# A change to a kernel

A Trainium2 kernel in Tile. Each change is traced through the code before it is run; then its result is given, and at the end why.

## The inputs

From the reference program:

~~~python
D_MODEL = 1024
BATCH = 1
SEQ = 256
DEPTH = 1
CHUNK = 64
Q_BLOCK = 128
HG_HEADS = 8
HG_DK = 128
HG_DV = D_MODEL // HG_HEADS
HG_KW = HG_HEADS * HG_DK
HG_VW = HG_HEADS * HG_DV
FOX_HEADS = 8
FOX_DH = 128
FOX_W = FOX_HEADS * FOX_DH
MEM_LEN = 256
MEM_HEADS = 4
MEM_DH = D_MODEL // MEM_HEADS
D_FF = 2816
N_BRANCH = 2
EPS = 1e-6
IN_SPLITS = [HG_KW, HG_KW, HG_VW, HG_VW, FOX_W, FOX_W, FOX_W, FOX_HEADS, N_BRANCH * D_MODEL]
IN_COLS = sum(IN_SPLITS)
IN_OFFSETS = list(np.cumsum(IN_SPLITS)[:-1])
kernel_name = "hgrn2_fox_macaron_sandwich_hybrid"
_drawn_inputs = setup_inputs
def setup_inputs(seed: int = 0) -> dict:
    key = jax.random.key(seed)
    ks = iter(jax.random.split(key, 40))
    f32 = jnp.float32
    def w(shape, fan_in):
        return jax.random.normal(next(ks), shape, f32) * (fan_in ** -0.5)
    def gain(shape):
        return 1.0 + 0.05 * jax.random.normal(next(ks), shape, f32)
    L, D = DEPTH, D_MODEL
    return {
        "x": jax.random.normal(next(ks), (BATCH, SEQ, D), f32),
        "mem": jax.random.normal(next(ks), (BATCH, MEM_LEN, D), f32),
        "ffn1_pre_g": gain((L, D)),
        "ffn1_w_in": w((L, D, 2 * D_FF), D),
        "ffn1_w_down": w((L, D_FF, D), D_FF),
        "ffn1_post_g": gain((L, D)),
        "mix_pre_g": gain((L, D)),
        "w_in": w((L, D, IN_COLS), D),
        "hg_lb_logits": 0.5 * jax.random.normal(next(ks), (L + 1, HG_HEADS, HG_DK), f32),
        "hg_norm_g": gain((L, HG_VW)),
        "fox_f_bias": 1.0 + 0.5 * jax.random.normal(next(ks), (L, FOX_HEADS), f32),
        "w_branch_a": w((L, HG_VW, D), HG_VW),
        "w_branch_b": w((L, FOX_W, D), FOX_W),
        "b_gate": 0.02 * jax.random.normal(next(ks), (L, N_BRANCH * D), f32),
        "w_out": w((L, D, D), D),
        "mix_post_g": gain((L, D)),
        "mem_pre_g": gain((L, D)),
        "mem_kv_g": gain((L, D)),
        "w_mq": w((L, D, D), D),
        "w_mkv": w((L, D, 2 * D), D),
        "w_mo": w((L, D, D), D),
        "mem_post_g": gain((L, D)),
        "ffn2_pre_g": gain((L, D)),
        "ffn2_w_in": w((L, D, 2 * D_FF), D),
        "ffn2_w_down": w((L, D_FF, D), D_FF),
        "ffn2_post_g": gain((L, D)),
    }
def setup_inputs(seed=0):
    import zlib
    import numpy as np
    out = dict(_drawn_inputs(seed))
    spreads = {}
    factors = {'b_gate': 8.0, 'ffn2_pre_g': 2.951, 'ffn2_post_g': 4.199}
    for name, (base, spread) in spreads.items():
        noise = np.random.default_rng([zlib.crc32(name.encode()), seed]).standard_normal(out[name].shape)
        drawn = base * np.exp(spread * noise) if base else spread * noise
        out[name] = __import__('jax').numpy.asarray(drawn.astype(out[name].dtype))
    for name, factor in factors.items():
        out[name] = (out[name] * factor).astype(out[name].dtype)
    return out
~~~

## The kernel

This version passes the check below. Parts that the changes do not touch are left out, as marked.

~~~python
import math
from contextlib import ExitStack, contextmanager
import concourse.bass as bass
import concourse.tile as tile
from concourse import mybir
from concourse.masks import make_identity
from concourse._compat import with_exitstack
F32 = mybir.dt.float32
F32R = mybir.dt.float32r
I32 = mybir.dt.int32
AF = mybir.ActivationFunctionType
ALU = mybir.AluOpType
AX = mybir.AxisListType
P = 128
D = 1024
T = 256
KB = D // P
D_FF = 2816
FC = 256
GF = 344
NFF = D_FF // FC
EPS = 1e-6
SC_RSTD = 0.375
BIG = 1e30
LEVELS = (0, 1, 2, 4, 8, 16, 32)
STAG = 3
L_ACT = 21
L_F1 = 24
L_IA = 36
L_WO = 28
L_MK = 108
L_MO = 21
L_F2 = 44
L_OA = 20
F_T = (8, 26)
F_O = (27, 42)
L_Y = 16
M_O = (24, 36)
R_AT = (18, 52, 86, 120, 160, 206, 252, 298, 344)
WARM = 8
X_AT = 11
QUADS = (4, 7)
_ORDER = [
    ("f1_in", 4 * NFF), ("f1_dn", 2 * NFF),
    ("q_a", 8), ("f_a", 8), ("i_a", 8), ("q_b", 8), ("k_b", 8), ("v_b", 8),
    ("gates", 16), ("br_a", 8), ("br_b", 8), ("w_out", 8),
    ("mk", 8), ("mv", 8), ("mq", 8), ("mo", 8),
    ("f2_in", 4 * NFF), ("f2_dn", 2 * NFF),
]
_AT = {}
_n = 0
for _name, _cnt in _ORDER:
    _AT[_name] = _n
    _n += _cnt
N_UNITS = _n
@with_exitstack
def block_kernel(ctx: ExitStack, tc: tile.TileContext, wts, head_in, gf_in, x_in, mem_in, memT_in, cols, rows, fbias, masks, out):
    nc = tc.nc
    V, S, G, PE = nc.vector, nc.scalar, nc.gpsimd, nc.tensor
    cp = ctx.enter_context(tc.tile_pool(name="consts", bufs=1))
    wp = ctx.enter_context(tc.tile_pool(name="weights", bufs=4))
    mp = ctx.enter_context(tc.tile_pool(name="data", bufs=21))
    sp = ctx.enter_context(tc.tile_pool(name="small", bufs=8))
    dp = ctx.enter_context(tc.tile_pool(name="dram", bufs=1, space=bass.MemoryType.DRAM))
    pp = ctx.enter_context(tc.tile_pool(name="psum", bufs=2, space=bass.MemoryType.PSUM))
    log = []
    def MM(*args, **kw):
        log.append(PE.matmul(*args, **kw).ins)
    @contextmanager
    def after(i):
        with tc.high_priority(), tc.issue_after(log[min(i, len(log) - 1)]):
            yield
    count = [0]
    def nm(s):
        count[0] += 1
        return f"{s}_{count[0]}"
    def m4(shape, dt=F32, n="m"):
        return mp.tile(shape, dt, tag="m4", name=nm(n))
    def s1(n=1, dt=F32, name="s"):
        return sp.tile([P, n], dt, tag=f"s{n}", name=nm(name), bufs=16)
    def acc():
        return pp.tile([P, 512], F32, tag="acc", name=nm("acc"), bufs=4)
    def mm():
        return pp.tile([P, 512], F32, tag="mm", name=nm("mm"), bufs=2)
    def trp():
        return pp.tile([P, 512], F32, tag="tr", name=nm("tr"), bufs=2)
    cache = {}
    loads = []
    def parts_of():
        return [wp.tile([P, D], F32R, tag=t, name=nm(t), bufs=8) for t in ("hi", "lo")]
    def load_split(src, n=512):
        raw = wp.tile([P, D], F32, tag="raw", name=nm("raw"), bufs=4)
        hi, lo = parts_of()
        r, h, l = raw, hi, lo
        if n < 512:
            r, h, l = (p.rearrange("p (k n) -> p k n", k=2)[:, :, :n] for p in (raw, hi, lo))
        loads.append(nc.sync.dma_start(r, src).ins)
        S.copy(h, r)
        V.tensor_tensor(out=l, in0=r, in1=h.bitcast(F32), op=ALU.subtract)
        return hi, lo
    def unit(name, i):
        u = _AT[name] + i
        if u not in cache:
            cache[u] = load_split(wts[u - 4])
        return cache[u]
    def chunk(name, c):
        return [unit(name, 4 * c + i) for i in range(4)]
    def blk(units, kb, n=512):
        hi, lo = units[kb // 2]
        o = (kb % 2) * 512
        return hi[:, o : o + n], lo[:, o : o + n]
    def split(hi, lo, src):
        S.copy(hi, src)
        V.tensor_tensor(out=lo, in0=src, in1=hi.bitcast(F32), op=ALU.subtract)
    class Pair:
        def __init__(self, n=2):
            self.h, self.l = [], []
            for _ in range(n):
                self.more()
        def more(self):
            self.h.append(m4([P, 4, T], F32R, "hT"))
            self.l.append(m4([P, 4, T], F32R, "lT"))
        def hi(self, kb, a=0, b=T):
            return self.h[kb // 4][:, kb % 4, a:b]
        def lo(self, kb, a=0, b=T):
            return self.l[kb // 4][:, kb % 4, a:b]
    def proj_tok(ps, X, units, h, n=512):
        a, b = h * P, h * P + P
        for kb in range(KB):
            wh, wl = blk(units, kb, n)
            MM(ps, X.hi(kb, a, b), wh, start=(kb == 0), stop=False)
            MM(ps, X.hi(kb, a, b), wl, start=False, stop=False)
            MM(ps, X.lo(kb, a, b), wh, start=False, stop=(kb == KB - 1))
    def proj_col(ps, X, units, cb):
        a, b = cb * P, cb * P + P
        for kb in range(KB):
            wh, wl = blk(units, kb)
            MM(ps, wh[:, a:b], X.hi(kb), start=(kb == 0), stop=False)
            MM(ps, wh[:, a:b], X.lo(kb), start=False, stop=False)
            MM(ps, wl[:, a:b], X.hi(kb), start=False, stop=(kb == KB - 1))
    def proj_col2(X, units, cbs):
        ps = mm()
        for j, cb in enumerate(cbs):
            proj_col(ps[:, j * T : (j + 1) * T], X, units, cb)
        return ps.rearrange("p (c t) -> p c t", c=2)
    def bc(a, shape, dim):
        return a.unsqueeze(dim).to_broadcast(shape)
    ones = cp.tile([P, P], F32, name="ones")
    V.memset(ones, 1.0)
    ident = cp.tile([P, P], F32, name="ident")
    make_identity(nc, ident)
    warm = s1(name="warm")
    xs = cp.tile([P, 2, D], F32, name="xs")
    cols_s = cp.tile([P, 64], F32, name="cols_s")
    fb_s = cp.tile([8, 1], F32, name="fb_s")
    masks_s = cp.tile([P, len(LEVELS), 64], I32, name="masks_s")
    junk = cp.tile([P, 512], F32, name="junk")
    G_F1, G_MIX, G_MEM, G_KV, G_F2, G_HG, C_LB = 0, 8, 16, 24, 32, 40, 48
    def rstd_of(s, scaled=True):
        v = s1(name="v")
        V.tensor_scalar(out=v, in0=s[:, 0:1], scalar1=s[:, 1:2], scalar2=D * EPS, op0=ALU.add, op1=ALU.add)
        y = s1(name="y")
        V.tensor_scalar(out=y.bitcast(I32), in0=v.bitcast(I32), scalar1=-0.5, scalar2=1597463007.0, op0=ALU.mult, op1=ALU.add)
        t = s1(name="t")
        V.scalar_tensor_tensor(out=t, in0=v, scalar=y, in1=y, op0=ALU.mult, op1=ALU.mult)
        z = s1(name="y")
        V.scalar_tensor_tensor(out=z, in0=t, scalar=3.0, in1=y, op0=ALU.subtract, op1=ALU.mult)
        t = s1(name="t")
        V.scalar_tensor_tensor(out=t, in0=v, scalar=z, in1=z, op0=ALU.mult, op1=ALU.mult)
        w = s1(name="t")
        V.scalar_tensor_tensor(out=w, in0=t, scalar=40.0 / 3.0, in1=t, op0=ALU.subtract, op1=ALU.mult)
        y = s1(name="y")
        V.scalar_tensor_tensor(out=y, in0=w, scalar=80.0, in1=z, op0=ALU.add, op1=ALU.mult)
        if not scaled:
            return y
        r = s1(name="rstd")
        V.tensor_scalar(out=r, in0=y, scalar1=-SC_RSTD, scalar2=None, op0=ALU.mult)
        return r
    def ssq(dst, src):
        S.activation(junk[:, : src.shape[-1]], src, AF.Square, accum_out=dst)
    def rstd_x(src):
        s = s1(2, name="ss2")
        for j in range(2):
            ssq(s[:, j : j + 1], src[j])
        return rstd_of(s)
    def x_halves(h):
        return [xs[:, h, 0:512], xs[:, h, 512:]]
    def row_of(r2):
        ps = trp()
        for h in range(2):
            dg = sp.tile([P, P], F32, tag="diag", name=nm("diag"), bufs=2)
            V.tensor_scalar(out=dg, in0=ident, scalar1=r2[h], scalar2=None, op0=ALU.mult)
            MM(ps[:, h * P : (h + 1) * P], ones, dg, start=True, stop=True)
        row = sp.tile([P, T], F32, tag="row", name=nm("row"), bufs=2)
        S.copy(row, ps[:, :T])
        return row
    def gain_split(X, kb, src, g, a=0, b=T, first=False):
        gs = cols_s[:, g + kb : g + kb + 1] if isinstance(g, int) else g
        if first:
            V.tensor_scalar(out=X.hi(kb, a, b), in0=src, scalar1=gs, scalar2=None, op0=ALU.mult)
        else:
            S.activation(X.hi(kb, a, b), src, AF.Copy, scale=gs)
        V.scalar_tensor_tensor(out=X.lo(kb, a, b), in0=src, scalar=gs, in1=X.hi(kb, a, b).bitcast(F32), op0=ALU.mult, op1=ALU.subtract)
    def mixed(X, r):
        row = row_of(r)
        full = [m4([P, 4, T], n="full") for _ in range(2)]
        for f, xh, xl in zip(full, X.h, X.l):
            G.tensor_tensor(out=f, in0=xh.bitcast(F32), in1=xl.bitcast(F32), op=ALU.add)
            G.tensor_tensor(out=f, in0=f, in1=bc(row, [P, 4, T], 1), op=ALU.mult)
        N = Pair()
        for q in range(2):
            split(N.h[q], N.l[q], full[q])
        sums = [m4([P, 2, 4, P], n="sums") for _ in range(2)]
        s1_, s2_, s3_, s4_ = (t[:, i] for t in sums for i in range(2))
        def form(o, x, y, op):
            for q in range(2):
                G.tensor_tensor(out=o[:, 2 * q : 2 * q + 2], in0=x(q), in1=y(q), op=op)
        def of(t):
            return lambda q: t[:, 2 * q : 2 * q + 2]
        def block(h, j):
            return lambda q: full[q][:, :, h * P : h * P + P].rearrange("p (k e) t -> p k e t", e=2)[:, :, j]
        form(s1_, block(1, 0), block(1, 1), ALU.subtract)
        form(s2_, of(s1_), block(0, 0), ALU.subtract)
        form(s3_, block(0, 0), block(1, 0), ALU.subtract)
        form(s4_, block(0, 1), of(s2_), ALU.add)
        out = []
        for t in sums:
            hi, lo = m4([P, 2, 4, P], F32R, "sh"), m4([P, 2, 4, P], F32R, "sl")
            split(hi, lo, t)
            out += [(hi[:, i], lo[:, i]) for i in range(2)]
        return N, out
    def to_T(X, src, h, g, qs=(0, 1)):
        for q in qs:
            ps = trp()
            for j in range(4):
                kb = 4 * q + j
                PE.transpose(ps[:, j * P : (j + 1) * P], src(kb), ident)
            for j in range(4):
                gain_split(X, 4 * q + j, ps[:, j * P : (j + 1) * P], g, h * P, h * P + P)
    def x_blocks(h):
        return lambda kb: xs[:, h, kb * P : (kb + 1) * P]
    def score_psum():
        return [p[:, a * T : (a + 1) * T] for p in (acc(), acc()) for a in range(2)]
    def load_row(i):
        r = m4([P, D], n="grow")
        nc.sync.dma_start(r, rows[i].partition_broadcast(P))
        return r
    def post(ps, h, grow, factor=1.0, store=False):
        s = s1(2, name="ss2")
        ts = []
        for j in range(2):
            ssq(s[:, j : j + 1], ps[j])
            t = sp.tile([P, 512], F32, tag="z2", name=nm("post"), bufs=3)
            V.scalar_tensor_tensor(out=t, in0=ps[j], scalar=-factor * SC_RSTD, in1=grow[:, j * 512 : (j + 1) * 512], op0=ALU.mult, op1=ALU.mult)
            ts.append(t)
        r = rstd_of(s, scaled=False)
        for j, (t, xh) in enumerate(zip(ts, x_halves(h))):
            V.scalar_tensor_tensor(out=xh, in0=t, scalar=r, in1=xh, op0=ALU.mult, op1=ALU.add)
            if store:
                nc.sync.dma_start(out[h * P : (h + 1) * P, j * 512 : (j + 1) * 512], xh)
    def post_last(ps, h, grow, factor):
        s = s1(2, name="ss2")
        ts = []
        for j in range(2):
            ssq(s[:, j : j + 1], ps[j])
            if j == 0:
                sums = s1(name="v")
                V.tensor_scalar(out=sums, in0=s[:, 0:1], scalar1=D * EPS, scalar2=None, op0=ALU.add)
            else:
                y = s1(name="y")
                S.activation(y, s[:, 1:2], AF.Sqrt, bias=sums)
                v = s1(name="v")
                V.tensor_tensor(out=v, in0=s[:, 1:2], in1=sums, op=ALU.add)
            t = sp.tile([P, 512], F32, tag="z2", name=nm("post"), bufs=3)
            V.scalar_tensor_tensor(out=t, in0=ps[j], scalar=-factor * 16.0, in1=grow[:, j * 512 : (j + 1) * 512], op0=ALU.mult, op1=ALU.mult)
            ts.append(t)
        z = s1(name="y")
        V.reciprocal(z, y)
        t = s1(name="t")
        V.scalar_tensor_tensor(out=t, in0=v, scalar=z, in1=z, op0=ALU.mult, op1=ALU.mult)
        r = s1(name="y")
        V.scalar_tensor_tensor(out=r, in0=t, scalar=3.0, in1=z, op0=ALU.subtract, op1=ALU.mult)
        for eng, a, b, queue in ((G, 512, 768, nc.scalar), (V, 0, 512, nc.sync), (V, 768, 1024, nc.sync)):
            xh = xs[:, h, a:b]
            t = ts[a // 512][:, a % 512 : a % 512 + b - a]
            if eng is G:
                S.activation(t, t, AF.Copy, scale=r)
                G.tensor_tensor(out=xh, in0=t, in1=xh, op=ALU.add)
            else:
                V.scalar_tensor_tensor(out=xh, in0=t, scalar=r, in1=xh, op0=ALU.mult, op1=ALU.add)
            queue.dma_start(out[h * P : (h + 1) * P, a:b], xh)
    def ffn(w_in, w_dn, X, r2, n_tok, i_row, first_half, second_half=None):
        acts = {}
        late = []
        ats = {}
        def flush(n):
            if late:
                c = late.pop(0)
                tr = trp()
                trv = tr.rearrange("p (j t) -> p j t", j=2)
                with after(n):
                    for h in range(2):
                        for j in range(2):
                            PE.transpose(trv[:, j, h * P : (h + 1) * P], ats[c, h][:, j * P : (j + 1) * P], ident)
                    split(acts[c][:, 0], acts[c][:, 1], trv)
        mix = []
        def act_evac(ps, c, h):
            sg = sp.tile([P, FC], F32, tag="c1", name=nm("sg"), bufs=7)
            if mix:
                silu = S.activation(sg, ps[:, :FC], AF.Silu)
            else:
                silu = S.activation(sg, ps[:, :FC], AF.Silu, scale=r2[h])
            if c == NFF - 1 and h == 1 and not first_half:
                with tc.issue_after(silu.ins):
                    S.activation(warm, ones[:, 0:1], AF.Sqrt)
            a = sp.tile([P, FC], F32, tag="c1", name=nm("at"), bufs=7)
            if mix:
                V.tensor_tensor(out=a, in0=ps[:, FC:], in1=sg, op=ALU.mult)
            else:
                V.scalar_tensor_tensor(out=a, in0=ps[:, FC:], scalar=r2[h], in1=sg, op0=ALU.mult, op1=ALU.mult)
            ats[c, h] = a
            if (c, 1 - h) in ats:
                late.append(c)
        def quad(c, n_down):
            N, ((s1h, s1l), (s2h, s2l), (s3h, s3l), (s4h, s4l)) = mix[0]
            for k in (c, c + 1):
                acts[k] = m4([P, 2, 2, T], F32R, "act")
            def two(src):
                hi, lo = (p.rearrange("p (i n) -> p i n", i=2) for p in parts_of())
                split(hi, lo, src)
                return [(hi[:, i], lo[:, i]) for i in range(2)]
            B11, B21, T1, wide, ones_, sums = [], [], [], [], [], []
            for q in range(2):
                W = wp.tile([P, 2, 2, 512], F32, tag="wide", name=nm("wide"), bufs=2)
                A, E = m4([P, 2, 512], n="ta"), m4([P, 2, 512], n="te")
                for i in range(2):
                    u = _AT[w_in] + 4 * c + 2 * q + i
                    raw = wp.tile([P, D], F32, tag="raw", name=nm("raw"), bufs=4)
                    loads.append(nc.sync.dma_start(raw, wts[u - 4]).ins)
                    loads.append(nc.sync.dma_start(W[:, i].rearrange("p j n -> p (j n)"), wts[u]).ins)
                    hi, lo = parts_of()
                    split(hi, lo, raw)
                    B11.append((hi[:, :512], lo[:, :512]))
                    B21.append((hi[:, 512:], lo[:, 512:]))
                    G.tensor_tensor(out=A[:, i], in0=raw[:, :512], in1=W[:, i, 0], op=ALU.add)
                    G.tensor_tensor(out=E[:, i], in0=raw[:, 512:], in1=W[:, i, 1], op=ALU.add)
                wide.append(W)
                ones_.append((A, E))
            for A, E in ones_:
                T1 += two(A)
            def X(h, j):
                hs = slice(h * P, h * P + P)
                return lambda i: (N.hi(2 * i + j)[:, hs], N.lo(2 * i + j)[:, hs])
            def F(h, l):
                return lambda i: (h[:, i], l[:, i])
            def prod(ps, A, B, i, start, stop=False):
                (ah, al), (bh, bl) = A(i), B[i]
                MM(ps, ah, bh, start=start and i == 0, stop=False, skip_group_check=True)
                MM(ps, ah, bl, start=False, stop=False, skip_group_check=True)
                MM(ps, al, bh, start=False, stop=i == 3, skip_group_check=True)
            def prods(ps, A, B, start, stop=False):
                for i in range(4):
                    prod(ps, A, B, i, start, stop)
            def keep(ps):
                t = sp.tile([P, 512], F32, tag="z2", name=nm("keep"), bufs=3)
                S.copy(t, ps)
                return t
            b1, b2, b3 = mm(), mm(), trp()
            for i in range(4):
                prod(b1, X(0, 0), B11, i, True)
                prod(b3, X(0, 1), B21, i, True, True)
            p1 = keep(b1)
            prods(b2, F(s1h, s1l), T1, True)
            V.tensor_tensor(out=p1, in0=p1, in1=b3, op=ALU.add)
            act_evac(p1, c, 0)
            T2 = []
            for (A, E), W in zip(ones_, wide):
                t = m4([P, 2, 512], n="t2")
                G.tensor_tensor(out=t, in0=A, in1=W[:, :, 1], op=ALU.add)
                T2 += two(t)
            down(n_down, 0)
            prods(b1, F(s2h, s2l), T2, False)
            w = keep(b1)
            T3 = []
            for W in wide:
                t = m4([P, 2, 512], n="t3")
                G.tensor_tensor(out=t, in0=W[:, :, 0], in1=W[:, :, 1], op=ALU.add)
                T3 += two(t)
            down(n_down, 1)
            prods(b1, F(s3h, s3l), T3, False)
            v = keep(b1)
            V.tensor_tensor(out=v, in0=b2, in1=v, op=ALU.subtract)
            act_evac(v, c + 1, 1)
            T4 = []
            for A, E in ones_:
                G.tensor_tensor(out=E, in0=A, in1=E, op=ALU.add)
                T4 += two(E)
            down(n_down + 1, 0)
            prods(b1, X(1, 1), T4, False, True)
            act_evac(b1, c, 1)
            B22 = []
            for W in wide:
                B22 += two(W[:, :, 1])
            down(n_down + 1, 1)
            prods(b2, F(s4h, s4l), B22, False, True)
            V.tensor_tensor(out=w, in0=b2, in1=w, op=ALU.subtract)
            act_evac(w, c + 1, 0)
        def act_tok(c, h):
            ps = mm()
            proj_tok(ps, X, chunk(w_in, c), h)
            act_evac(ps, c, h)
        def act_first(c, bank):
            u = chunk(w_in, c)
            outs = [bank(), bank()]
            for kb in range(KB):
                wh, wl = blk(u, kb)
                for i in range(3):
                    for h in range(2):
                        a, b = h * P, h * P + P
                        x, w = ((X.hi(kb, a, b), wh), (X.lo(kb, a, b), wh), (X.hi(kb, a, b), wl))[i]
                        MM(outs[h], x, w, start=(kb == 0 and i == 0), stop=(kb == KB - 1 and i == 2))
            return outs
        def down(c, h, cols=((0, 512), (512, 1024))):
            act = acts[c]
            hs = slice(h * P, (h + 1) * P)
            for j in range(2):
                wh, wl = unit(w_dn, 2 * c + j)
                ah, al = act[:, 0, j, hs], act[:, 1, j, hs]
                for lo, up in cols:
                    for i, (a, w) in enumerate(((ah, wh), (ah, wl), (al, wh))):
                        MM(accs[h][lo // 512][:, lo % 512 : lo % 512 + up - lo], a, w[:, lo:up], start=(c == 0 and j == 0 and i == 0), stop=(c == NFF - 1 and j == 1 and i == 2))
        for c in range(n_tok):
            acts[c] = m4([P, 2, 2, T], F32R, "act")
        for h in range(2):
            m = len(log)
# ... lines 436 to 439 left out
        accs = None
        done = 0
        if callable(r2):
            outs = [act_first(c, acc) for c in range(2)]
            r2 = r2()
            for c in range(2):
                acts[c] = m4([P, 2, 2, T], F32R, "act")
                for h in range(2):
                    act_evac(outs[c][h], c, h)
            n_tok = 2
        for c in range(n_tok, NFF):
            if c in acts:
                continue
            if not first_half and c in QUADS:
                quad(c, done)
                done += 2
                continue
            acts[c] = m4([P, 2, 2, T], F32R, "act")
            if c == 2 and first_half:
                n = len(log)
                outs = act_first(c, mm)
                for h in range(2):
                    flush(n + L_ACT + 24 * h)
                    act_evac(outs[h], c, h)
            else:
                for h in range(2):
                    n = len(log)
                    act_tok(c, h)
                    if c == 2 or c > NFF - STAG + 1 or c - 2 in QUADS and not first_half:
                        flush(n + L_ACT)
            if c == QUADS[0] - 2 and not first_half:
                mix.append(mixed(X, r2))
                X = mix[0][0]
            if c == 6:
                grow = load_row(i_row)
                if first_half:
                    with tc.issue_after(loads[-1]):
                        nc.sync.dma_start(masks_s, masks)
            if accs is None:
                accs = [[acc(), acc()], [acc(), acc()]]
            while done < min(c - 1, NFF - STAG):
                n = len(log)
                for h in range(2):
                    down(done, h)
                flush(n + L_ACT)
                done += 1
        left, right = (0, 512), (512, 1024)
        m = len(log)
        for cut in (left, right):
            for c in range(NFF - STAG, NFF):
                down(c, 0, (cut,))
        flush(m + L_ACT)
        post(accs[0], 0, grow, 0.5, not first_half)
        m = len(log)
        if first_half:
            for c in range(NFF - STAG, NFF):
                down(c, 1)
            first_half(m)
            post(accs[1], 1, grow, 0.5)
        else:
            for cut in (left, right):
                for c in range(NFF - STAG, NFF):
                    down(c, 1, (cut,))
            post_last(accs[1], 1, grow, 0.5)
    X1 = Pair()
    heads = [wp.tile([P, D], F32, tag="raw", name=nm("head"), bufs=4) for kb in range(4)]
    for _ in range(2):
        wide = wp.tile([P, 2, D], F32, tag="wide", name=nm("head"), bufs=2)
        heads += [wide[:, 0], wide[:, 1]]
    for kb in range(KB):
        loads.append(nc.sync.dma_start(heads[kb][:, : T + 512 + KB], head_in[kb]).ins)
    warm_last = S.activation(warm, ones[:, 0:1], AF.Silu).ins
    wps = trp()
    for _ in range(WARM):
        MM(wps[:, :P], ones, ones, start=True, stop=True)
    lo_last = warm_last
    for kb in range(KB):
# ... lines 517 to 520 left out
        with tc.issue_after(lo_last):
            S.copy(hi, w)
        gain_split(X1, kb, heads[kb][:, :T], heads[kb][:, T + 512 + kb : T + 512 + kb + 1], first=kb == 0)
        lo_last = V.tensor_tensor(out=lo, in0=w, in1=hi.bitcast(F32), op=ALU.subtract).ins
    def norm_1():
        with tc.issue_after(loads[X_AT]):
            for h in range(2):
                nc.sync.dma_start(xs[:, h], x_in[:, h])
        with tc.issue_after(loads[-1]):
            nc.sync.dma_start(cols_s, cols)
            nc.sync.dma_start(fb_s, fbias)
        return [rstd_x(x_halves(h)) for h in range(2)]
    X2 = Pair()
    r2 = [None, None]
    def half(X, r, h, g, *ms):
        for i, m in enumerate(ms):
            with after(m):
                to_T(X, x_blocks(h), h, g, (i,) if len(ms) == 2 else (0, 1))
        r[h] = rstd_x(x_halves(h))
    ffn("f1_in", "f1_dn", X1, norm_1, 0, 0, lambda m: half(X2, r2, 0, G_MIX, m + L_F1))
    iv = [m4([P, 2, 512], n="iv") for _ in range(2)]
    for h in range(2):
        m = len(log)
# ... lines 544 to 550 left out
    lbv = cp.tile([P, 8], F32, name="lbv")
    olb = cp.tile([P, 8], F32, name="olb")
    l2 = cols_s[:, C_LB : C_LB + 16].rearrange("p (i h) -> p i h", i=2)
    lmx = s1(8, name="lmx")
    V.tensor_tensor(out=lmx, in0=l2[:, 0], in1=l2[:, 1], op=ALU.max)
    le = s1(16, name="le")
    V.tensor_tensor(out=le.rearrange("p (i h) -> p i h", i=2), in0=l2, in1=bc(lmx, [P, 2, 8], 1), op=ALU.subtract)
    with tc.issue_after(iv_last):
        S.activation(le, le, AF.Exp)
    lsum = s1(8, name="lsum")
    V.tensor_tensor(out=lsum, in0=le[:, 0:8], in1=le[:, 8:16], op=ALU.add)
    V.reciprocal(lsum, lsum)
    V.tensor_tensor(out=lbv, in0=le[:, 0:8], in1=lsum, op=ALU.mult)
    V.tensor_scalar(out=olb, in0=lbv, scalar1=-1.0, scalar2=1.0, op0=ALU.mult, op1=ALU.add)
    fT, kT_, qT_ = [], [], []
    for c in range(2):
        u = chunk("f_a", c)
        f, k = m4([P, 4, T], n="f"), m4([P, 4, T], n="k")
        for j in range(2):
            js = slice(2 * j, 2 * j + 2)
            ps = proj_col2(X2, u, (2 * j, 2 * j + 1))
            f_last = V.tensor_tensor(out=f[:, js], in0=ps, in1=bc(row2, [P, 2, T], 1), op=ALU.mult).ins
            S.activation(f[:, js], f[:, js], AF.Sigmoid)
            for i in (2 * j, 2 * j + 1):
                hd = 4 * c + i
                V.tensor_scalar(out=f[:, i], in0=f[:, i], scalar1=olb[:, hd : hd + 1], scalar2=lbv[:, hd : hd + 1], op0=ALU.mult, op1=ALU.add)
        V.tensor_scalar(out=k, in0=f, scalar1=-1.0, scalar2=1.0, op0=ALU.mult, op1=ALU.add)
        fT.append(f)
        kT_.append(k)
    for c in range(2):
        u = chunk("q_a", c)
        q = m4([P, 4, T], n="q")
        for j in range(2):
            js = slice(2 * j, 2 * j + 2)
            ps = proj_col2(X2, u, (2 * j, 2 * j + 1))
            z = sp.tile([P, 2, T], F32, tag="z2", name=nm("z2"), bufs=3)
            V.tensor_tensor(out=z, in0=ps, in1=bc(row2, [P, 2, T], 1), op=ALU.mult)
            S.activation(q[:, js], z, AF.Sigmoid)
            V.tensor_tensor(out=q[:, js], in0=q[:, js], in1=z, op=ALU.mult)
        qT_.append(q)
    masks32 = cp.tile([P, len(LEVELS) - 1, 32], I32, name="masks32")
    with tc.issue_after(f_last):
        V.tensor_tensor(out=masks32, in0=masks_s[:, : len(LEVELS) - 1, 0:32], in1=masks_s[:, : len(LEVELS) - 1, 32:64], op=ALU.bitwise_or)
    def odd(a, m):
        return a.rearrange("p (n i m) -> p n i m", i=2, m=m)[:, :, 1] if m else a
    def odd_even(g, m):
        Qv = qT_[g].rearrange("p h t -> p (h t)").rearrange("p (a i m) -> p a i m", i=2, m=m)[:, :, 1]
        Kv = kT_[g].rearrange("p h t -> p (h t)").rearrange("p (a i m) -> p a i m", i=2, m=m)[:, :, 0]
        return Qv, Kv
    class Rec:
        def __init__(self, g):
            self.g, self.f = g, fT[g]
            self.aux = m4([P, D], n="aux")
            self.ATd = self.aux[:, 256:512]
            self.T = [self.aux[:, 512:], sp.tile([P, T], F32, tag="tq", name=nm("tq"), bufs=2)]
            G.memset(self.ATd, 0.0)
            self.AT = self.f.rearrange("p h t -> p (h t)").rearrange("p (h b t) -> p h b t", h=4, b=2)
            self.cur = self.f.rearrange("p h t -> p (h t)")
            self.li = 0
        def products(self, m):
            K, Q = kT_[self.g], qT_[self.g]
            self.ps = acc()
            if m < 32:
                w = 16 if m else 32
                for i in range(4):
                    for b in range(2):
# ... lines 617 to 625 left out
            elif m == 64:
                for i in range(4):
                    for b in range(2):
                        t0 = 128 * b
                        MM(self.ps[64 * b : 64 * b + 64, i * 64 : i * 64 + 64], K[:, i, t0 : t0 + 64], Q[:, i, t0 + 64 : t0 + 128], start=True, stop=True)
            else:
                for i in range(4):
                    MM(self.ps[:, i * P : (i + 1) * P], K[:, i, 0:128], Q[:, i, 128:256], start=True, stop=True)
        def grow(self, m):
            K, Q = kT_[self.g], qT_[self.g]
# ... lines 636 to 640 left out
            Qv, Kv = odd_even(self.g, m)
            V.tensor_tensor(out=Qv, in0=Qv, in1=bc(Tv[:, :, 0], [P, n, m], 2), op=ALU.mult)
            V.tensor_tensor(out=Kv, in0=Kv, in1=bc(Tv[:, :, 1], [P, n, m], 2), op=ALU.mult)
            if m < 64:
                nxt = self.T[self.li % 2]
# ... lines 646 to 652 left out
        def keep(self, m, li):
            ps, AT = self.ps, self.AT
            if m == 0:
                V.copy_predicated(self.ATd.rearrange("p (a t) -> p a t", t=32), bc(masks32[:, li], [P, 8, 32], 1), ps[:, :256].rearrange("p (a t) -> p a t", t=32))
            elif m < 32:
                V.copy_predicated(odd(self.ATd, m), bc(odd(masks32[:, li], m), [P, 8, 16 // m, m], 1), ps[:, :128].rearrange("p (n m) -> p n m", m=m))
            elif m == 32:
                for k in range(4):
                    S.copy(AT[32 * k : 32 * k + 32, :, :, 32 * k : 32 * k + 32], self.ATd[32 * k : 32 * k + 32].rearrange("p (h b t) -> p h b t", h=4, b=2))
                for c in range(2):
                    S.copy(AT[64 * c : 64 * c + 32, :, :, 64 * c + 32 : 64 * c + 64], ps[64 * c : 64 * c + 32, :256].rearrange("p (h b t) -> p h b t", h=4, b=2))
            elif m == 64:
                for b in range(2):
                    S.copy(AT[0:64, :, b, 64:128], ps[64 * b : 64 * b + 64, :256].rearrange("p (h t) -> p h t", h=4))
            else:
                self.A128 = self.aux[:, 512:].rearrange("p (h t) -> p h t", h=4)
                S.copy(self.A128, ps.rearrange("p (h t) -> p h t", h=4))
    recs = [Rec(0), Rec(1)]
    r0 = len(log)
    Gt = [m4([P, D], n="G") for _ in range(2)]
    zf = [s1(8, name="zf") for _ in range(2)]
    for c in range(3):
        u = [load_split(gf_in[4 * c + i], GF) for i in range(4)]
        n = min(GF, D - c * GF)
        for h in range(2):
            ps = mm()
            proj_tok(ps[:, :GF], X2, u, h, GF)
            sg = sp.tile([P, 512], F32, tag="z2", name=nm("z2"), bufs=3)[:, :n]
# ... lines 681 to 684 left out
    fz = sp.tile([8, T], F32, tag="fz", name="fz", bufs=1)
    fa = sp.tile([8, T], F32, tag="fa", name="fa", bufs=1)
    cc = sp.tile([8, T], F32, tag="fz", name="cc", bufs=1)
    cd = dp.tile([8, T], F32, name="cd")
    def forget(m):
        pf = trp()
        with after(m):
            for h in range(2):
                PE.transpose(pf[0:8, h * P : (h + 1) * P], zf[h], ident)
        V.tensor_scalar(out=fz, in0=pf[0:8, :T], scalar1=fb_s, scalar2=None, op0=ALU.add)
        V.scalar_tensor_tensor(out=fa, in0=fz, scalar=-1.0, in1=fz, op0=ALU.mult, op1=ALU.max)
        with tc.issue_after(sig_last):
            S.activation(fa, fa, AF.Exp, scale=-1.0)
        S.activation(fa, fa, AF.Ln, bias=1.0)
        V.scalar_tensor_tensor(out=fa, in0=fz, scalar=0.0, in1=fa, op0=ALU.min, op1=ALU.subtract)
        V.tensor_tensor_scan(out=cc, data0=ones[0:8, 0:1].to_broadcast([8, T]), data1=fa, initial=0.0, op0=ALU.mult, op1=ALU.add)
        G.dma_start(cd, cc)
    kb_, qb_, vb_ = [], [], []
    for c in range(2):
        for name, lst, sc in (("k_b", kb_, 1.0), ("q_b", qb_, 1.0 / math.sqrt(128.0))):
            u = chunk(name, c)
            t = m4([P, 4, T], n=name)
            m = len(log)
            for j in range(2):
                ps = proj_col2(X2, u, (2 * j, 2 * j + 1))
                for i in range(2):
                    V.scalar_tensor_tensor(out=t[:, 2 * j + i], in0=ps[:, i], scalar=sc, in1=row2, op0=ALU.mult, op1=ALU.mult)
            lst.append(t)
            if c == 0 and name == "k_b":
                forget(m + 30)
    for li, m in enumerate(LEVELS + (64, 128)):
        with after(r0 + R_AT[li]):
            for r in recs:
# ... lines 718 to 724 left out
    OA = Pair()
    for h in range(2):
# ... lines 727 to 735 left out
        for j in range(2):
            V.scalar_tensor_tensor(out=Gt[h][:, j * 512 : (j + 1) * 512], in0=ps[j], scalar=r, in1=Gt[h][:, j * 512 : (j + 1) * 512], op0=ALU.mult, op1=ALU.mult)
    cbc = m4([P, 8, P], n="cbc")
    G.dma_start(cbc, cd[:, 0:P].partition_broadcast(P))
    cbm = []
    for g in range(2):
        t = m4([P, 4, T], n="cbm")
        G.dma_start(t, cd[4 * g : 4 * g + 4, :].partition_broadcast(P))
        tv = t.rearrange("p h (b s) -> p (h b) s", b=2)
        G.affine_select(out=tv, in_=tv, pattern=[[0, 8], [-1, P]], compare_op=ALU.is_ge, fill=BIG, base=0, channel_multiplier=1)
        cbm.append(t)
    ct = s1(16, name="ct")
    pc = trp()
# ... lines 749 to 752 left out
    def fox_scores(g):
        k, q = kb_[g], qb_[g]
        for h in range(2):
            ns = P * (h + 1)
            if h == 0:
                pv = trp().rearrange("p (i s) -> p i s", i=4)
                pv = [pv[:, i] for i in range(4)]
                p = sp.tile([P, 4, P], F32, tag="z2", name=nm("p0"), bufs=3)
            else:
                pv = score_psum()
                p = m4([P, 4, T], n="p1")
            mx, sm = s1(4, name="mx"), s1(4, name="sm")
            for i in range(4):
                MM(pv[i], q[:, i, h * P : (h + 1) * P], k[:, i, :ns], start=True, stop=True)
            for i in range(4):
                hd = 4 * g + i
                c1 = ct[:, h * 8 + hd : h * 8 + hd + 1]
                if h == 1:
                    V.scalar_tensor_tensor(out=p[:, i, 0:P], in0=pv[i][:, 0:P], scalar=c1, in1=cbc[:, hd], op0=ALU.add, op1=ALU.subtract)
                ds_ = slice(h * P, (h + 1) * P)
                V.scalar_tensor_tensor(out=p[:, i, ds_], in0=pv[i][:, ds_], scalar=c1, in1=cbm[g][:, i, ds_], op0=ALU.add, op1=ALU.subtract)
            V.tensor_reduce(out=mx, in_=p, axis=AX.X, op=ALU.max, negate=True)
            for i in range(4):
                S.activation(p[:, i], p[:, i], AF.Exp, bias=mx[:, i : i + 1], accum_out=sm[:, i : i + 1])
            V.reciprocal(sm, sm)
            V.tensor_tensor(out=p, in0=p, in1=bc(sm, [P, 4, ns], 2), op=ALU.mult)
            ps_[g, h] = p
    def fox_pT(g):
        pT0 = m4([P, 4, T], n="pT0")
        pT1 = sp.tile([P, 4, P], F32, tag="pT1", name=nm("pT1"), bufs=1)
        for h in range(2):
            for b in range(h + 1):
# ... lines 785 to 788 left out
                if b == 0:
                    S.copy(pT0[:, :, h * P : (h + 1) * P], trv)
                else:
                    V.tensor_copy(pT1, trv)
        pT0s.append(pT0)
        pT1s.append(pT1)
    OB = Pair(0)
    def fox_out(g):
        v, pT0, pT1 = vb_[g], pT0s[g], pT1s[g]
        OB.more()
        for j in range(2):
            po = acc()
            for a in range(2):
                i = 2 * j + a
                isl = slice(i * P, (i + 1) * P)
                MM(po[:, a * T : (a + 1) * T], v[:, 0, isl], pT0[:, i], start=True, stop=False)
                MM(po[:, a * T + P : (a + 1) * T], v[:, 1, isl], pT1[:, i], start=False, stop=True)
            i2 = slice(2 * j, 2 * j + 2)
            split(OB.h[g][:, i2], OB.l[g][:, i2], po.rearrange("p (a t) -> p a t", a=2))
    fox_scores(0)
    fox_scores(1)
    for c in range(2):
        u = chunk("v_b", c)
        t = m4([P, 2, 512], n="v_b")
        for h in range(2):
            ps = mm()
            proj_tok(ps, X2, u, h)
            S.activation(t[:, h, :], ps, AF.Copy, scale=r2[h])
        vb_.append(t)
    for h in range(2):
        with after(len(log) - L_OA * (2 - h)):
# ... lines 820 to 822 left out
    def gates(c):
        u = chunk("gates", c)
        z = m4([P, 2, 512], n="zg")
        if c % 2 == 0:
            brows.append(wp.tile([P, 2, D], F32, tag="wide", name=nm("brow"), bufs=2))
# ... lines 828 to 830 left out
        for h in range(2):
            ps = mm()
            proj_tok(ps, X2, u, h)
            V.scalar_tensor_tensor(out=z[:, h], in0=ps, scalar=r2[h], in1=brow, op0=ALU.mult, op1=ALU.add)
        zs.append(z)
    m = len(log)
    gates(0)
    for g in range(2):
        with after(m + F_T[g]):
            fox_pT(g)
        with after(m + F_O[g]):
            fox_out(g)
    memT_s = [m4([P, 4, T], n="memT") for _ in range(2)]
    for j in range(2):
        nc.sync.dma_start(memT_s[j], memT_in[:, 4 * j : 4 * j + 4, :])
    M = Pair()
# ... lines 847 to 849 left out
    for h in range(2):
        ms = m4([P, D], n="ms")
        nc.sync.dma_start(ms, mem_in[:, h])
        rm.append(rstd_x([ms[:, 0:512], ms[:, 512:]]))
    for c in range(1, 4):
        gates(c)
# ... lines 856 to 858 left out
    Y = Pair()
    def y_T(c, h, m):
        tr = trp()
        with after(m):
            for i in range(4):
                PE.transpose(tr[:, i * P : (i + 1) * P], zs[c][:, h, i * P : (i + 1) * P], ident)
            hs = slice(h * P, (h + 1) * P)
            split(Y.h[c][:, :, hs], Y.l[c][:, :, hs], tr.rearrange("p (i t) -> p i t", i=4))
    for c in range(2):
        for name, X, zc in (("br_a", OA, c), ("br_b", OB, 2 + c)):
            u = chunk(name, c)
            for h in range(2):
# ... lines 871 to 879 left out
                if zc != c:
                    za = zs[c][:, h]
                    V.tensor_tensor(out=za, in0=za, in1=z, op=ALU.add)
    def rows_proj(ps, X, name, h, kbs, cols=(0, 1)):
        a, b = h * P, h * P + P
        for kb in kbs:
            wh, wl = unit(name, kb)
            for n in cols:
                ns = slice(n * 512, (n + 1) * 512)
                for i, (xx, w) in enumerate(((X.hi(kb, a, b), wh), (X.hi(kb, a, b), wl), (X.lo(kb, a, b), wh))):
                    MM(ps[n], xx, w[:, ns], start=(kb == 0 and i == 0), stop=(kb == KB - 1 and i == 2))
    X3 = Pair()
# ... lines 892 to 904 left out
    KM, QM, VM = Pair(0), Pair(0), Pair(0)
    m = len(log)
    for c in range(2):
        u = chunk("mk", c)
        KM.more()
        for j in range(2):
            js = slice(2 * j, 2 * j + 2)
            ps = proj_col2(M, u, (2 * j, 2 * j + 1))
            t = sp.tile([P, 2, T], F32, tag="z2", name=nm("km"), bufs=3)
            V.tensor_tensor(out=t, in0=ps, in1=bc(rowm, [P, 2, T], 1), op=ALU.mult)
            split(KM.h[c][:, js], KM.l[c][:, js], t)
            if j == 0:
# ... lines 917 to 924 left out
    def mem_v(c):
        u = chunk("mv", c)
        VM.more()
        for h in range(2):
            ps = mm()
            proj_tok(ps, M, u, h)
            vh = VM.h[c].rearrange("p a t -> p (a t)")[:, h * 512 : (h + 1) * 512]
            vl = VM.l[c].rearrange("p a t -> p (a t)")[:, h * 512 : (h + 1) * 512]
            S.activation(vh, ps, AF.Copy, scale=rm[h])
            V.scalar_tensor_tensor(out=vl, in0=ps, scalar=rm[h], in1=vh.bitcast(F32), op0=ALU.mult, op1=ALU.subtract)
    mem_v(0)
    pT = Pair()
    for h in range(2):
        a, b = h * P, (h + 1) * P
        sc = s1(name="sc")
        V.tensor_scalar(out=sc, in0=r3[h], scalar1=1.0 / 16.0, scalar2=None, op0=ALU.mult)
# ... lines 941 to 950 left out
        V.tensor_scalar(out=mx, in0=mx, scalar1=sc, scalar2=None, op0=ALU.mult)
        p = m4([P, 4, T], n="pm")
        for i in range(4):
            S.activation(p[:, i], pv[i], AF.Exp, bias=mx[:, i : i + 1], scale=sc, accum_out=sm[:, i : i + 1])
        V.reciprocal(sm, sm)
        V.tensor_tensor(out=p, in0=p, in1=bc(sm, [P, 4, T], 2), op=ALU.mult)
        for sb in range(2):
            tr = trp()
# ... lines 959 to 962 left out
    AO = Pair()
# ... lines 964 to 996 left out
    def second(m):
        half(X4, r4, 1, G_F2, m + L_F2)
    ffn("f2_in", "f2_dn", X4, r4, 2, 3, None, second)
def _layout(inputs):
# ... lines 1001 to 1003 left out
    def by_cols(w):
        n = w.shape[1] // 512
        return w.reshape(4, 2, P, n, 512).transpose(3, 0, 2, 1, 4).reshape(n * 4, P, D)
    def ff_cols(w):
        w = w.reshape(4, 2, P, 2, NFF, FC).transpose(4, 0, 2, 1, 3, 5)
        return w.reshape(NFF * 4, P, D)
    def by_rows(w):
        return w.reshape(-1, P, D)
    wi = a["w_in"][0]
    names = ("q_a", "f_a", "i_a", "g_a", "q_b", "k_b", "v_b")
    parts = {n: by_cols(wi[:, i * D : (i + 1) * D]) for i, n in enumerate(names)}
    gf = np.concatenate([wi[:, 3 * D : 4 * D], wi[:, 7 * D : 7 * D + 8]], axis=1)
    gf = gf.reshape(4, 2, P, 3, GF).transpose(3, 0, 2, 1, 4).reshape(12, P, 2, GF)
# ... lines 1017 to 1028 left out
    def nat(x):
        return x[0].reshape(2, P, D).transpose(1, 0, 2)
    def tra(x):
        return x[0].T.reshape(KB, P, T).transpose(1, 0, 2)
    def col(v):
        return v.reshape(-1, P).T
# ... lines 1035 to 1055 left out
def kernel(**inputs):
# ... lines 1057 to 1060 left out
    for name, a in _layout(inputs).items():
        arrays[f"in_{name}_dram"] = a
        args.append(nc.dram_tensor(f"in_{name}_dram", a.shape, mybir.dt.from_np(a.dtype), kind="ExternalInput").ap())
    args.append(nc.dram_tensor("out_0_dram", (T, D), F32, kind="ExternalOutput").ap())
# ... lines 1065 to 1069 left out
~~~

## The check

Each version is built for the chip and then run in the instruction-level simulator with its race detector on. The run must end, and the outputs must be finite and agree with the reference within bounds. A version can fail by a data race, a semaphore race, a deadlock, NaN or inf, wrong values, a read of memory that it has not written, or a refusal by the build. The simulator fills memory that was never written with NaN and refuses most reads of bytes that still belong to an earlier tile. Tile gives a tile its slot at its first write; tiles of one tag take their slots in the order in which the code first writes them, while other ready work may be reordered; a deadlock over slots is found when the kernel is built.

## Change 1, to the kernel above

~~~diff
--- before.py
+++ after.py
@@ -39,7 +39,7 @@
 R_AT = (18, 52, 86, 120, 160, 206, 252, 298, 344)
 WARM = 8
 X_AT = 11
-QUADS = (4, 7)
+QUADS = (5, 8)
 _ORDER = [
     ("f1_in", 4 * NFF), ("f1_dn", 2 * NFF),
     ("q_a", 8), ("f_a", 8), ("i_a", 8), ("q_b", 8), ("k_b", 8), ("v_b", 8),
@@ -205,8 +205,8 @@
         row = row_of(r)
         full = [m4([P, 4, T], n="full") for _ in range(2)]
         for f, xh, xl in zip(full, X.h, X.l):
-            G.tensor_tensor(out=f, in0=xh.bitcast(F32), in1=xl.bitcast(F32), op=ALU.add)
-            G.tensor_tensor(out=f, in0=f, in1=bc(row, [P, 4, T], 1), op=ALU.mult)
+            V.tensor_tensor(out=f, in0=xh.bitcast(F32), in1=xl.bitcast(F32), op=ALU.add)
+            V.tensor_tensor(out=f, in0=f, in1=bc(row, [P, 4, T], 1), op=ALU.mult)
         N = Pair()
         for q in range(2):
             split(N.h[q], N.l[q], full[q])
@@ -214,7 +214,7 @@
         s1_, s2_, s3_, s4_ = (t[:, i] for t in sums for i in range(2))
         def form(o, x, y, op):
             for q in range(2):
-                G.tensor_tensor(out=o[:, 2 * q : 2 * q + 2], in0=x(q), in1=y(q), op=op)
+                V.tensor_tensor(out=o[:, 2 * q : 2 * q + 2], in0=x(q), in1=y(q), op=op)
         def of(t):
             return lambda q: t[:, 2 * q : 2 * q + 2]
         def block(h, j):
@@ -329,10 +329,9 @@
                 hi, lo = (p.rearrange("p (i n) -> p i n", i=2) for p in parts_of())
                 split(hi, lo, src)
                 return [(hi[:, i], lo[:, i]) for i in range(2)]
-            B11, B21, T1, wide, ones_, sums = [], [], [], [], [], []
+            B11, B21, wide, raws, first, second_, fourth = ([] for _ in range(7))
             for q in range(2):
                 W = wp.tile([P, 2, 2, 512], F32, tag="wide", name=nm("wide"), bufs=2)
-                A, E = m4([P, 2, 512], n="ta"), m4([P, 2, 512], n="te")
                 for i in range(2):
                     u = _AT[w_in] + 4 * c + 2 * q + i
                     raw = wp.tile([P, D], F32, tag="raw", name=nm("raw"), bufs=4)
@@ -342,12 +341,19 @@
                     split(hi, lo, raw)
                     B11.append((hi[:, :512], lo[:, :512]))
                     B21.append((hi[:, 512:], lo[:, 512:]))
-                    G.tensor_tensor(out=A[:, i], in0=raw[:, :512], in1=W[:, i, 0], op=ALU.add)
-                    G.tensor_tensor(out=E[:, i], in0=raw[:, 512:], in1=W[:, i, 1], op=ALU.add)
+                    raws.append(raw)
                 wide.append(W)
-                ones_.append((A, E))
-            for A, E in ones_:
-                T1 += two(A)
+            for q, W in enumerate(wide):
+                t1, t2, t4 = (m4([P, 2, 512], n="sum") for _ in range(3))
+                for i in range(2):
+                    V.tensor_tensor(out=t1[:, i], in0=raws[2 * q + i][:, :512], in1=W[:, i, 0], op=ALU.add)
+                V.tensor_tensor(out=t2, in0=t1, in1=W[:, :, 1], op=ALU.add)
+                for i in range(2):
+                    V.tensor_tensor(out=t4[:, i], in0=t2[:, i], in1=raws[2 * q + i][:, 512:], op=ALU.add)
+                first.append(t1)
+                second_.append(t2)
+                fourth.append(t4)
+            T1 = two(first[0]) + two(first[1])
             def X(h, j):
                 hs = slice(h * P, h * P + P)
                 return lambda i: (N.hi(2 * i + j)[:, hs], N.lo(2 * i + j)[:, hs])
@@ -373,35 +379,27 @@
             prods(b2, F(s1h, s1l), T1, True)
             V.tensor_tensor(out=p1, in0=p1, in1=b3, op=ALU.add)
             act_evac(p1, c, 0)
-            T2 = []
-            for (A, E), W in zip(ones_, wide):
-                t = m4([P, 2, 512], n="t2")
-                G.tensor_tensor(out=t, in0=A, in1=W[:, :, 1], op=ALU.add)
-                T2 += two(t)
             down(n_down, 0)
+            T2 = two(second_[0]) + two(second_[1])
             prods(b1, F(s2h, s2l), T2, False)
             w = keep(b1)
+            down(n_down, 1)
             T3 = []
             for W in wide:
-                t = m4([P, 2, 512], n="t3")
-                G.tensor_tensor(out=t, in0=W[:, :, 0], in1=W[:, :, 1], op=ALU.add)
-                T3 += two(t)
-            down(n_down, 1)
+                V.tensor_tensor(out=W[:, :, 0], in0=W[:, :, 0], in1=W[:, :, 1], op=ALU.add)
+                T3 += two(W[:, :, 0])
             prods(b1, F(s3h, s3l), T3, False)
             v = keep(b1)
             V.tensor_tensor(out=v, in0=b2, in1=v, op=ALU.subtract)
             act_evac(v, c + 1, 1)
-            T4 = []
-            for A, E in ones_:
-                G.tensor_tensor(out=E, in0=A, in1=E, op=ALU.add)
-                T4 += two(E)
             down(n_down + 1, 0)
+            T4 = two(fourth[0]) + two(fourth[1])
             prods(b1, X(1, 1), T4, False, True)
             act_evac(b1, c, 1)
+            down(n_down + 1, 1)
             B22 = []
             for W in wide:
                 B22 += two(W[:, :, 1])
-            down(n_down + 1, 1)
             prods(b2, F(s4h, s4l), B22, False, True)
             V.tensor_tensor(out=w, in0=b2, in1=w, op=ALU.subtract)
             act_evac(w, c + 1, 0)
@@ -467,10 +465,12 @@
                     act_tok(c, h)
                     if c == 2 or c > NFF - STAG + 1 or c - 2 in QUADS and not first_half:
                         flush(n + L_ACT)
+            if c == NFF - 1:
+                flush(n + L_ACT)
             if c == QUADS[0] - 2 and not first_half:
                 mix.append(mixed(X, r2))
                 X = mix[0][0]
-            if c == 6:
+            if c == (6 if first_half else 7):
                 grow = load_row(i_row)
                 if first_half:
                     with tc.issue_after(loads[-1]):
~~~

### Trace

1. The hunks, in order.
- `QUADS = (5, 8)`: moves the two `quad` calls and `mixed` in the second `ffn`; touches `acts`, `late`, `done`.
- `mixed`: adds, multiply and `form` move from `G` to `V`; `m4` tiles, `row`.
- `quad`: `A`, `E` dropped; `raws` kept; six `m4` tiles `t1`, `t2`, `t4` per quad; tags `raw` (4), `wide` (2), `m4` (21).
- `quad`: T2 and T4 come from the ready sums; T3 is formed in place in `W[:, :, 0]`; each `down` moves ahead of the `two` calls; tags `hi`, `lo` (8 each), PSUM `b1`, `b2`, `accs`.
- Main loop: an extra `flush` at `c == NFF - 1`.
- `load_row(i_row)` moves to c = 7 in the second `ffn`.

2. Are the sums unchanged? Write a = raw[:512], b = raw[512:], c = W0, d = W1. Before: T1 = a+c, T2 = a+c+d, T3 = c+d, T4 = (a+c)+(b+d). After: t1 = a+c, t2 = t1+d, t4 = t2+b, T3 = c+d. Only T4's fp32 summation order differs. `W[:, :, 0]` is overwritten after `t1` has read it, and B22 reads only `W[:, :, 1]`. Index `raws[2 * q + i]` matches the append order. Operands are fp32 SBUF at partition 0, legal on VectorE, in `mixed` too.

3. Second `ffn` loop (`n_tok` = 2, NFF = 11, `NFF - STAG` = 8). Lines 436 to 439, which handle chunks 0 and 1, are left out; `late` is taken as [0, 1].
- c=2: h=0 flushes 0, h=1 flushes 1 (chunk 2 appended just before). `done < 1`: down(0), flush pops 2; done=1.
- c=3: late=[3]; `mixed` runs (5−2); down(1), flush 3; done=2.
- c=4: `mix` is set and `X` is `N`, so the unscaled `act_evac` branch is consistent; down(2), flush 4; done=3.
- c=5: `quad(5, 3)` does down(3), down(4), both flushed; done=5; late=[6, 5].
- c=6: skipped by `if c in acts`.
- c=7: 5 is in QUADS; flushes 6, then 5 (late=[5, 7]). `load_row` runs here, so `grow` is bound. `done < 6`: down(5), flush 7; done=6.
- c=8: `quad(8, 6)`, down(6), down(7), both flushed; done=8; late=[9, 8]; c=9 skipped.
- c=10: flushes 9, then 8; the new line flushes 10. Tail: down(8), (9), (10) find all `acts` written; the later `flush` meets an empty `late`.
Every chunk is written before its `down`, and each goes down once.

4. First `ffn`: at c=10 the two flushes pop 9 and 10 (c=9 left late=[9]), so the extra `flush` does nothing there. `grow` still loads at 6.

5. Tag `c1`, 7 slots. At c=10, h=0 the live `at` tiles are four (8, 9) plus `sg` and `a`: 6. Flush 9 frees two before h=1. Peak under 7, as at c=7.

6. Tags `raw` and `wide` in a quad. Four raws fill four slots. They are released after `split`, `t1`, `t4`, which need only both W tiles and `m4`, `hi` and `lo` slots. `down(n_down, 0)` loads two more raws after that point in the code. W tiles last until B22; the next quad's W waits for that without a cycle, provided `m4` and `hi`/`lo` move.

7. Tags `hi`/`lo`, 8 slots, in write order in `quad(5, 3)`. B11/B21: 4; T1: 2, total 6. The b1/b3 products free 4, `prods(b2, ...)` frees 2. `down(n,0)` caches 2 units, live until `down(n,1)`; T2 adds 2: 4 live. T3: 2 after the units go. `down(n+1,0)` 2, T4 2, B22 2. Held over from earlier: chunk 4's four units, freed by `act_tok(4,1)`, and the two units of `down(2, h)`, freed by `down(2, 1)`. No count reaches 9.

8. Tag `m4`, 21 slots: the real growth. A slot is taken at first write, so `acts[k]` count from their `flush`, and `grow` from its DMA. Long-lived at `quad(5, 3)`: N 4, split sums `sh`/`sl` 4, `acts[3]`, `acts[4]` 2. X4's four tiles end in `mixed` (last reads: `act_tok(3)` and the adds to `full`); `full` ends in the `form` calls and `sums` in its splits. Base 10, plus six sums: 16. Before the change at `quad(4)`: base 10, A/E 4, t2 and t3 up to 2 or more: also about 16. At `quad(8, 6)`: N 4, sums 4, `acts[6]`, `acts[7]`, `grow`: 11, plus 6 is 17. The old `quad(7)` held `grow` too (loaded at c=6), 11 plus 4 plus transient t2/t3. Needed without waiting for release: old 11+4+4 = 19 at worst, new 17. Four slots remain under 21. Tiles from the left-out lines 964 to 996 are not counted; none of the printed `ffn` lines reads one except X4.

9. `mixed` at c=3: X4 4, `full` 2, N 4, `sums` 2, `sh`/`sl` 4 is 16; `acts[1]`, `acts[2]` live: 18; `acts[3]` is written later. The old call at c=2 had `acts[0]`, `acts[1]`: the same 18. X4 frees once `full` is formed, so this stays short of 21.

10. Engine order on VectorE. New neighbours in `quad`: four `lo` subtracts, then the sums, then T1's `lo`. The sums wait on DMAs into W and on `m4` slots freed by earlier work only. The in-place T3 add waits on `t1` (earlier) and feeds `S.copy(hi, src)`; Tile tracks those reads and writes. `mixed` on V waits on `row` from `S.copy(row, ps[:, :T])`, whose `dg` writes precede it on V. No wait points forward.

11. PSUM. `b1, b2 = mm(), mm()` take both `mm` slots, `b3` one `tr` slot; the previous `act_tok` tiles are released by `act_evac`. `down` writes `accs` banks, never b1 or b2, so moving it leaves the written bits of b1 intact for the `start=False` continuations. The reads `keep(b1)` precede the next `prods(b1, ...)` as before. After `quad(8, 6)`, `act_tok(10, h)` needs b1 and b2 released by `act_evac(b1, c, 1)` and the subtract into `w`, which depend on nothing later.

12. Tag `z2`, 3 slots: `p1`, `w`, `v` per quad, unchanged; `post` follows after all are read.

13. The `warm` Sqrt at `c == NFF - 1 and h == 1` still fires in `act_tok(10, 1)`. Three flushes at c=10 use `after(n + L_ACT)`: matmul 21 of the 24 just logged. The third uses `n` of h=1 and transposes `ats[10, 1]`, which needs matmul 23; the edge points back to an earlier matmul, so no cycle arises. Transposes go to `tr` banks, not the open `mm` group.

14. Weighing. The algebra holds, every `acts` entry is flushed before use, and the slot counts stay inside their limits, with `m4` at 17 of 21 the tightest new one. The riskiest new access is the tail's `down(10, 0, ...)` reading `acts[10]`; `if c == NFF - 1: flush(n + L_ACT)` writes it first. A slot deadlock at build is the remaining possibility. The forecast is a pass.

Verdict before the run: it passes the check (chance of passing: 77 in 100).

### Result

The version passed the check. It also gave the right result on a Trainium2 chip.

## Why change 1 passed

A near version read memory that it had not written, or went out of bounds:

~~~text
RuntimeError: Attempt to read data for sbuf tensor act_1440_7640 (id: 1249) accessed memory that's potentially conflicting with
  - act_1249_6824 (line 78, id: 1072)
~~~

From that version to this one:

~~~diff
--- before.py
+++ after.py
@@ -466,4 +466,6 @@
                     if c == 2 or c > NFF - STAG + 1 or c - 2 in QUADS and not first_half:
                         flush(n + L_ACT)
+            if c == NFF - 1:
+                flush(n + L_ACT)
             if c == QUADS[0] - 2 and not first_half:
                 mix.append(mixed(X, r2))
~~~

The rule comes from the code: `acts[c]` is written only by `split(acts[c][:, 0], acts[c][:, 1], trv)` in `flush`, which pops one entry of `late` per call, so every chunk needs a flush before its first `down`.

With `QUADS = (5, 8)`, `quad(8, 6)` leaves `late` = [8, 9] and `done` = 8. At c=10 the two flushes in the h loop pop 8, then 9, and 10 stays queued. The `while` does not run, since `min(c - 1, NFF - STAG)` is 8. The tail calls `down(c, 0, (cut,))` for 8, 9, 10 before `flush(m + L_ACT)`.

`if c == NFF - 1: flush(n + L_ACT)` pops 10 first. In the near version, without it, the matmuls of `down(10, 0, ...)` read an unwritten tile. The message fits: `act_1440_7640`, an `act` tile (the only one left unflushed is `acts[10]`), is read while its bytes still belong to the earlier `act_1249_6824`. On a chip the half-0 sums would take stale data (not run).

With `QUADS = (4, 7)` the same tail was safe: c=9 flushed 7 and 8 in the h loop and 9 in the `while` after `down(7, h)`, and at c=10 the flush of h=1 popped 10.

The trace in hindsight. The forecast was right. Step 3 decided it: following `late` to c=10 showed "the new line flushes 10" before the tail's `down`, and step 14 named that read as the riskiest. Steps 3, 4 and 5 hold false details that do not change the verdict. Step 3 has the order after a quad backwards: `act_evac(b1, c, 1)` queues c before `act_evac(w, c + 1, 0)` queues c + 1, so `late` is [5, 6] and [8, 9], c=7 flushes 5 then 6, and c=10 flushes 8 then 9. Step 5's "Flush 9" is therefore flush 8. Step 4 is false that c=9 left `late` = [9] in the first `ffn`: the `while` at c=9 pops 9, so at c=10 only the flush of h=1 pops anything, chunk 10, and the extra `flush` still does nothing there. Step 3 rested on an assumed `late` of [0, 1] from left-out lines, and step 8 left the tiles of another omitted block uncounted. The result settles both, and the doubt about a slot deadlock on `m4` at build.

To carry over. When a schedule constant such as `QUADS` moves in a loop with a one-pop-per-call queue like `late`, run the queue by hand to the last trip and check that each tile's write comes before its first reader in the tail.
